# A change to a kernel

A Trainium2 kernel in raw Bass. Each change is traced through the code before it is run; then its result is given, and at the end why.

## The inputs

From the reference program:

~~~python
D_MODEL = 1024
BATCH = 1
SEQ = 1024
DEPTH = 1
DEC_BATCH = 8
DEC_SEQ = 1
PAST_LEN = 256
PAGE_SIZE = 128
RET_HEADS = 4
RET_DK = 128
RET_DV = 256
RET_CHUNK = 128
RET_QK = RET_HEADS * RET_DK
RET_V = RET_HEADS * RET_DV
ATT_GROUPS = ((128, 1), (512, 4), (2048, 16))
N_GROUPS = 3
HEADS_PER_GROUP = 4
ATT_HEADS = N_GROUPS * HEADS_PER_GROUP
HEAD_DIM = 64
ATT_BLOCK = 128
ATT_W = ATT_HEADS * HEAD_DIM
ATT_OUT = HEADS_PER_GROUP * HEAD_DIM
D_FF = -(-8 * D_MODEL // (3 * 256)) * 256
COL_SIZES = (RET_QK, RET_QK, RET_V, RET_V, ATT_W, ATT_W, ATT_W, D_MODEL, D_MODEL)
D_IN = 2 * RET_QK + 2 * RET_V + 3 * ATT_W + 2 * D_MODEL
RMS_EPS = 1e-6
GN_EPS = 1e-5
kernel_name = 'retention_dilated_attn_hybrid_step'
_drawn_inputs = setup_inputs
def setup_inputs(seed: int = 0) -> dict:
    key = jax.random.key(seed)
    ks = jax.random.split(key, 16)
    f32 = jnp.float32
    nrm = jax.random.normal
    wl = [min(w, PAST_LEN) for (w, _) in ATT_GROUPS]
    return {
        'x_prompt': nrm(ks[0], (BATCH, SEQ, D_MODEL), f32),
        'x_sample': nrm(ks[1], (DEC_BATCH, DEC_SEQ, D_MODEL), f32),
        'state_ret': nrm(ks[2], (DEPTH, DEC_BATCH, RET_HEADS, RET_DK, RET_DV), f32),
        'cache_kv_w128': nrm(ks[3], (DEPTH, DEC_BATCH, wl[0], 2, HEADS_PER_GROUP, HEAD_DIM), f32),
        'cache_kv_w512': nrm(ks[4], (DEPTH, DEC_BATCH, wl[1], 2, HEADS_PER_GROUP, HEAD_DIM), f32),
        'cache_kv_w2048': nrm(ks[5], (DEPTH, DEC_BATCH, wl[2], 2, HEADS_PER_GROUP, HEAD_DIM), f32),
        'norm_mix': 1.0 + 0.01 * nrm(ks[6], (DEPTH, D_MODEL), f32),
        'w_in': nrm(ks[7], (DEPTH, D_MODEL, D_IN), f32) * D_MODEL ** -0.5,
        'w_ret_branch': nrm(ks[8], (DEPTH, RET_V, D_MODEL), f32) * RET_V ** -0.5,
        'w_att_branch': nrm(ks[9], (DEPTH, ATT_OUT, D_MODEL), f32) * ATT_OUT ** -0.5,
        'w_out': nrm(ks[10], (DEPTH, D_MODEL, D_MODEL), f32) * D_MODEL ** -0.5,
        'norm_ffn': 1.0 + 0.01 * nrm(ks[11], (DEPTH, D_MODEL), f32),
        'w_gate_up': nrm(ks[12], (DEPTH, D_MODEL, 2 * D_FF), f32) * D_MODEL ** -0.5,
        'w_down': nrm(ks[13], (DEPTH, D_FF, D_MODEL), f32) * D_FF ** -0.5,
        'norm_final': 1.0 + 0.01 * nrm(ks[14], (D_MODEL,), f32),
    }
def setup_inputs(seed=0):
    import zlib
    import numpy as np
    out = dict(_drawn_inputs(seed))
    spreads = {}
    factors = {'norm_mix': 3.446, 'norm_ffn': 7.862, 'norm_final': 5.747}
    for name, (base, spread) in spreads.items():
        noise = np.random.default_rng([zlib.crc32(name.encode()), seed]).standard_normal(out[name].shape)
        drawn = base * np.exp(spread * noise) if base else spread * noise
        out[name] = __import__('jax').numpy.asarray(drawn.astype(out[name].dtype))
    for name, factor in factors.items():
        out[name] = (out[name] * factor).astype(out[name].dtype)
    return out
~~~

## The kernel

This version passes the check below. Parts that the changes do not touch are left out, as marked.

~~~python
from contextlib import ExitStack
import numpy as np
import concourse.bass as bass
from concourse import mybir
F32 = mybir.dt.float32
F32R = mybir.dt.float32r
ALU = mybir.AluOpType
ACT = mybir.ActivationFunctionType
AX_X = mybir.AxisListType.X
ds = bass.ds
P = 128
D = 1024
SEQ = 1024
SAMPLES = 8
TOKENS = SEQ + SAMPLES
PIECES = 3
PIECE = TOKENS // PIECES
KT = D // P
HEADS, DK, DV = 4, 128, 256
CHUNKS = SEQ // P
GROUPS = 3
DILATION = (1, 4, 16)
KEPT = (128, 512, 1024)
AH, HD = 4, 64
# ... lines 25 to 29 left out
KIND = 768
RMS_EPS, GN_EPS = 1e-6, 1e-5
MASKED = -1e30
ROWS_B1, ROWS_B2 = 64, 16
ROWS_B = ROWS_B1 + ROWS_B2 + GROUPS
S_ROWS = 64 + SAMPLES
OUT_ROW = AH * (HD + 2)
U_HEAD0 = 0
U_HEADS = 4
U_GROUP0 = U_HEADS + 6 * (HEADS - 1)
U_GATE3 = U_GROUP0 + 6
U_GATE0 = U_GATE3 + 2
# ... lines 42 to 49 stand in the diff
HALF, QUAD, KH = TOKENS // 2, TOKENS // 4, KT // 2
PAIRS_FF = D_FF // (2 * P)
# ... lines 52 to 62 left out
T_FREE1 = T_PREP1 + PREP[1]
T_PREV1 = T_FREE1 + 2 * TILE_TASKS
# ... lines 65 to 72 stand in the diff
RET_AT.update({(1, 0): 6, (1, 1): 7, (1, 2): 8, (1, 3): 9, (1, 5): 10, (1, 6): 11, (1, 7): 12, (2, 0): 13})
RET_AT.update({(2, 1 + j): 14 + j for j in range(7)})
RET_AT.update({(3, 0): 21, (3, 3): 22, (4, 4): 23, (4, 5): 24, (4, 6): 25, (4, 7): 26, (5, 1): 27})
TILE_AT = (1, 1, 5, 6, 8, 8)
# ... lines 77 to 83 stand in the diff
CONSTS = {}
_at = 0
# ... lines 86 to 90 left out
def tables():
# ... lines 92 to 101 left out
    parts = {
# ... lines 103 to 109 left out
    sa, sb = np.zeros((P, P)), np.zeros((P, ROWS_B))
# ... lines 111 to 118 left out
    for name, (at, n) in CONSTS.items():
# ... lines 120 to 130 left out
class Place:
    def __init__(self, first, per=0, turn=None):
        assert first % 2 == 0 and per % 2 == 0
        self.first, self.per, self.turn = first, per, turn
    def n(self, j):
        at = self.first + j
        return at if self.turn is None else self.turn * self.per + at
    def half(self, j):
        at = (self.first + j) // 2
        return at if self.turn is None else self.turn * (self.per // 2) + at
class Steps:
    def __init__(self, eng, sem):
        self.eng, self.sem, self.count, self.shift = eng, sem, 0, None
# ... lines 144 to 149 left out
        self.saved = (self.count, self.shift, per)
# ... lines 151 to 155 left out
def wait(eng, sem, value):
    if not isinstance(value, int) or value > 0:
        eng.wait_ge(sem, value)
def build(nc, a, out):
    ctx = ExitStack()
    with ctx:
        def sb(name, shape, dt=F32, stack=ctx):
            return stack.enter_context(nc.sbuf_tensor(name, shape, dt))
        def scratch(name, shape):
            return nc.dram_tensor(name, shape, F32, kind="Internal").ap()
        def sem(name):
            return ctx.enter_context(nc.semaphore(name))
        a_hi = sb("a_hi", [P, KT, TOKENS], F32R)
        with ExitStack() as s:
            gate_a = sb("gate_a", [P, 2, TOKENS], stack=s)
        a_lo = sb("a_lo", [P, KT, TOKENS], F32R)
        with ExitStack() as s:
            wide = sb("wide", [P, KT, TOKENS], stack=s)
        s_lo = sb("s_lo", [P, KT, TOKENS], F32R)
        with ExitStack() as s:
            w_raw = sb("w_raw", [P, 2, KT, P], stack=s)
            w_part = sb("w_part", [P, 2, 2, KT, P], F32R, stack=s)
# ... lines 178 to 182 left out
        def const(name, rows=P):
            at, n = CONSTS[name]
# ... lines 185 to 190 left out
        with ExitStack() as s:
            stage = sb("stage", [P, 2, TOKENS], stack=s)
# ... lines 193 to 215 left out
            with ExitStack() as r:
# ... lines 217 to 224 left out
                o_ext = sb("o_ext", [P, 2, 2, AH, HD + 2], stack=r)
        with ExitStack() as s:
# ... lines 227 to 237 stand in the diff
                        kv_a = sb("kv_a", [P, SAMPLES, 2, 4 * HD], stack=z)
                        kv_b = sb("kv_b", [ROWS_B, SAMPLES, 2, 4 * HD], stack=z)
                        s_score = sb("s_score", [P, 2, 32], stack=z)
                        s_prob = sb("s_prob", [32, P + ROWS_B], stack=z)
# ... lines 242 to 252 stand in the diff
        with ExitStack() as s:
            temp = sb("temp", [P, 2, TOKENS], stack=s)
# ... lines 255 to 267 left out
        with ExitStack() as s:
            unit_ps = [s.enter_context(nc.psum_tensor(f"unit_ps{g}", [P, PIECES, 512], F32)) for g in range(2)]
# ... lines 270 to 279 left out
        att_rows = scratch("att_rows", [GROUPS, SEQ, OUT_ROW])
        sample_rows = scratch("sample_rows", [3, SAMPLES, KIND])
# ... lines 282 to 292 left out
        merged = sem("merged")
        root = sem("root")
        rstd_ready = sem("rstd_ready")
        w_loaded = [sem(f"w_loaded{i}") for i in range(2)]
        w_high = sem("w_high")
        w_split = sem("w_split")
        unit_done = sem("unit_done")
        unit_free = [sem(f"unit_free{g}") for g in range(2)]
        task_done = [sem(f"task_done{b}") for b in range(2)]
        task_free = [sem(f"task_free{b}") for b in range(2)]
        a_ready = sem("a_ready")
        b_ready = sem("b_ready")
        dve_step = sem("dve_step")
        act_step = sem("act_step")
        silu_done = sem("silu_done")
# ... lines 308 to 313 left out
        spilled = [sem(f"spilled{i}") for i in range(2)]
        att_loaded = sem("att_loaded")
        window = sem("window")
        peak = sem("peak")
        exps = sem("exps")
        rows_stored = [sem(f"rows_stored{i}") for i in range(2)]
        v_stored = sem("v_stored")
        k_stored = [sem(f"k_stored{i}") for i in range(4)]
        qkv_loaded = sem("qkv_loaded")
        cache_loaded = sem("cache_loaded")
# ... lines 324 to 327 left out
        parts_loaded = sem("parts_loaded")
        mrg_dve = sem("mrg_dve")
        mrg_act = sem("mrg_act")
        gate_loaded = [sem(f"gate_loaded{i}") for i in range(2)]
        gate_a_loaded = [sem(f"gate_a_loaded{i}") for i in range(2)]
# ... lines 333 to 338 stand in the diff
        s_ready = sem("s_ready")
        pair_loaded = [sem(f"pair_loaded{i}") for i in range(2)]
# ... lines 341 to 357 left out
        w_in, w_ret, w_att, w_out, w_gu, w_down = (
# ... lines 359 to 362 left out
        def flat(ap):
            return ap.rearrange("p a b -> p (a b)")
        def pieces(ap):
            return ap.rearrange("p (n t) -> p n t", n=PIECES)
# ... lines 367 to 370 left out
        first, second = slice(0, HALF), slice(HALF, TOKENS)
# ... lines 372 to 381 left out
        def source(s, raw):
            return (raw[:, 0:KH, 0:P], raw[:, KH:KT, 0:P], mixed[:, 1], mixed[:, 0], mixed[:, 2], mixed[:, 3],
                    raw[:, KH:KT, P:2 * P])[s]
# ... lines 385 to 390 stand in the diff
            if g == 0:
                return ap[:, ds(t * P, tokens)]
# ... lines 393 to 398 left out
        def _(sp):
            def load(pl, j, kt, src):
                wait(sp, w_split, pl.n(j) - 1)
                sp.dma_start(w_raw[:, j % 2, 0:kt, :], src).then_inc(w_loaded[j % 2], 16)
# ... lines 403 to 422 left out
            sp.dma_start(flat(inner[:]), a["c_inner"]).then_inc(table_loaded, 16)
# ... lines 424 to 442 left out
            with sp.Fori(0, KT - 1) as m:
                gate_loads(Place(U_GATES, 2, m), m + 1)
            def gate_load(buffer, m, kind, loaded):
# ... lines 446 to 477 stand in the diff
            def pair_load(x, raw, t):
                sp.dma_start(raw[:], w_gu[:, :, ds(t * 2 * P + x * D_FF, 2 * P)]).then_inc(pair_loaded[x], 16)
            sp.wait_ge(x_spilled, 16)
            sp.wait_ge(unit_done, U_OUT)
            x_load(0)
            for m in range(KT):
                if m + 2 < KT:
                    load(Place(U_OUT), m + 2, KT, w_out[:, :, (m + 2) * P:(m + 3) * P])
                elif m + 2 == KT:
                    sp.wait_ge(w_split, U_DOWN)
                    pair_load(0, raw_a, 0)
                sp.wait_ge(unit_free[m % 2], Place(U_OUT).half(m) + 1)
# ... lines 490 to 495 left out
            sp.wait_ge(unit_done, U_DOWN)
            pair_load(1, raw_b, 0)
            def h_store(t):
                sp.wait_ge(h_done, t * 2 + 2)
                sp.dma_start(h_spill[ds(t * 2, 2)].rearrange("f p t -> p f t"), h_out[:]).then_inc(h_stored, 16)
# ... lines 501 to 546 left out
            sp.wait_ge(unit_done, U_FINAL)
# ... lines 548 to 558 left out
            sp.wait_ge(v_stored, 16 * GROUPS)
            for x in range(4):
                sp.wait_ge(k_stored[x], 16 * K_STORES[GROUPS][x])
            sp.wait_ge(smp_out, 16 * GROUPS)
        @block.gpsimd
# ... lines 564 to 570 stand in the diff
                pool.tensor_tensor(part[:, 0], raw, one, ALU.mult).then_inc(w_high, 1)
                pool.wait_ge(w_high, pl.n(j) + 1)
                pool.tensor_tensor(part[:, 1], raw, part[:, 0].bitcast(F32), ALU.subtract).then_inc(w_split, 1)
# ... lines 574 to 595 stand in the diff
                    split(Place(U_OUT + 2, 2, i), j, KT)
            def mix(t, x, i, minuend, subtrahend):
                pool.tensor_tensor(mixed[:, i], minuend, subtrahend, ALU.subtract).then_inc(mixed_ready, 1)
            def mixed_by(t, x, i):
                pool.wait_ge(mixed_ready, t * 8 + (4 * x + i + 1))
            def low(t, x, s, raw):
                pool.wait_ge(part_high, t * (2 * PRODUCTS) + (PRODUCTS * x + s + 1))
                pool.tensor_tensor(part_slot(s)[:, 1], source(s, raw), part_slot(s)[:, 0].bitcast(F32), ALU.subtract).then_inc(part_split, 1)
            def pair_weights(t, x, raw, begun=None):
# ... lines 605 to 607 left out
                if begun is not None:
                    low(t, x, 0, raw)
                    low(t, x, 1, raw)
                    pool.wait_ge(unit_done, begun)
# ... lines 612 to 633 left out
            for c, nf in enumerate(FF_CHUNKS):
                at = 2 if c == 0 else 0
                with pool.Fori(0, (KT - at) // 2) as i:
                    for j in range(2):
                        split(Place(U_DOWN + 8 * c + at, 2, i), j, nf)
# ... lines 639 to 647 stand in the diff
                    if between:
                        between(k)
                    if ready:
# ... lines 651 to 659 stand in the diff
            def begin(pl, j):
                wait(pe, task_free[j % 2], pl.half(j))
# ... lines 662 to 664 left out
            def taken(pl, j):
                pe.wait_ge(task_free[j % 2], pl.half(j) + 1)
# ... lines 667 to 672 left out
            for t in range(CHUNKS + 1):
                rows = P if t < CHUNKS else SAMPLES
# ... lines 675 to 769 left out
            def tile_scores(pl, nth, buf, prev, tiles):
# ... lines 771 to 773 left out
                for t in range(tiles):
                    for pair in range(2):
                        at = (2 * t + pair) * keys
                        for e in range(2):
                            half = slice(64 * e, 64 * e + 64)
# ... lines 779 to 788 left out
            def tile_values(pl, e, buf, prev, tiles, v_tiles):
                ps = begin(pl, 4 + e)
                for t in range(tiles):
                    for pair in range(2):
                        at, col = (2 * t + pair) * HD, (2 * pair + e) * HD
# ... lines 794 to 806 left out
            def beside(*args):
                def between(k):
# ... lines 809 to 818 left out
            with pe.Fori(0, 3) as i:
                for x in range(2):
                    up = Place(U_GROUPS + 2 * x, 4, i)
                    unit(up, 0, KT, a_hi, a_lo,
                         between=beside(Place(T_TILES0 + 6 * x, 12, i), i * 2 + (1 + x), (1 + x) % 2, True, 1,
# ... lines 824 to 828 left out
            for x in range(2):
                unit(Place(U_GATES + 2), x, KT, a_hi, a_lo,
                     between=beside(Place(T_FREE1 + 6 * x), 8 + x, x, False, 2, (2 * x, 2 * x + 1)))
            with pe.Fori(0, 2) as i:
                for x in range(2):
                    unit(Place(U_GATES + 4, 2, i), x, KT, a_hi, a_lo,
                         between=beside(Place(T_PREV1 + 6 * x, 12, i), i * 2 + (10 + x), x, True, 1,
                                        (i * 2 + x, i * 2 + (4 + x))))
            unit(Place(U_GATES + 8), 0, KT, a_hi, a_lo)
# ... lines 838 to 848 stand in the diff
                if j < 6:
                    for q in range(4 - 2 * (j % 2)):
# ... lines 851 to 872 left out
            def merge_task(j):
                if j == 0:
                    pe.wait_ge(mrg_dve, 2)
                ps = begin(Place(T_MERGE), j)
                for pair in range(2):
                    for q in range(2):
                        mm = pe.transpose(ps[:, (2 * pair + q) * P:(2 * pair + q + 1) * P],
                                          ao_tok[:, 2 * j + q, pair * P:(pair + 1) * P], ident)
                end(mm, j)
            def late_tasks(m):
                def between(k):
                    for j in range(T_NORM2 - T_SAMPLE):
# ... lines 885 to 900 stand in the diff
            def product(t, x, s, ready=None):
                ps = (z_ps[x], q_ps, z_ps[x], r_ps, z_ps[x], q_ps, r_ps)[s]
                more = s in (2, 4, 6)
                pe.wait_ge(part_split, t * (2 * PRODUCTS) + (PRODUCTS * x + s + 1))
                for k in range(KH):
                    if ready:
                        pe.wait_ge(ready[0], ready[1][k])
                    hi, lo = moving(s, k)
# ... lines 909 to 918 left out
            def pair(t, x, start=False):
                if start and x == 0:
                    pe.wait_ge(unit_free[0], U_DOWN // 2)
# ... lines 922 to 968 left out
        def _(act):
# ... lines 970 to 1104 left out
            def tile(pl, nth, buf, prev, tiles, dst, following):
                keys = 2 * P if prev else P
                for e in range(2):
                    act.wait_ge(peak, nth * 2 + (e + 1))
                    for x in range(tiles):
                        for pair in range(2):
                            s = probs[:, buf, e, (2 * x + pair) * keys:(2 * x + pair + 1) * keys]
                            o = o_ext[:, buf, x, 2 * pair + e, :]
                            ins = act.activation(s, s, ACT.Exp, bias=o[:, HD + 1:HD + 2], accum_out=o[:, HD:HD + 1])
                    ins.then_inc(exps, 1)
                if following:
                    following()
                for e in range(2):
                    ps = full(pl, 4 + e)[:, 0:tiles * 2 * HD].rearrange("p (x d) -> p x d", d=HD)
                    o = o_ext[:, buf, 0:tiles].rearrange("p x h d -> p (x h) d")[:, e::2, 0:HD]
                    empty(act.activation(o, ps, ACT.Copy), 4 + e)
                for e in range(2):
                    act.wait_ge(task_free[e], pl.half(4 + e) + 1)
                act.wait_ge(exps, nth * 2 + 2)
                act.dma_start(dst, o_ext[:, buf, 0:tiles].rearrange("p x h d -> p x (h d)")).then_inc(rows_stored[buf], 16)
# ... lines 1125 to 1169 left out
            gate(Place(U_GATES + 8), 1, 5)
            def high_part(k):
                act.activation(a_hi[:, k, :], wide[:, k, :], ACT.Copy).then_inc(a_high, 1)
# ... lines 1173 to 1180 stand in the diff
                     (lambda: windows(2, 2 * n + 2, (n + 1) % 2, False, 2)) if n < 3 else next_stage)
                if n < 3:
                    gate(Place(U_GATES + 10 + 2 * (n // 2)), n % 2, 6 + n // 2)
            pl = Place(T_SAMPLE)
            def sample_rows_out(j):
# ... lines 1186 to 1233 stand in the diff
            def row_high(m):
                act.wait_ge(a_raw, m + 1)
                c = first if m < KH else slice(0, TOKENS)
                act.activation(a_hi[:, m, c], wide[:, m, c], ACT.Copy).then_inc(a_high, 1)
            def square(m):
                act.wait_ge(unit_free[m % 2], Place(U_OUT).half(m) + 1)
                act.wait_ge(summed, m + 1)
                act.activation(temp[:, 1, :], temp[:, 0, :], ACT.Square).then_inc(squared, 1)
            def sums_high(k):
                act.wait_ge(s_raw, k + 1)
                act.activation(s2_hi[:, k, :], wide[:, k, first], ACT.Copy).then_inc(s_high, 1)
                act.activation(a_hi[:, k, second], wide[:, KH + k, second], ACT.Copy).then_inc(s_high, 1)
                act.activation(a_lo[:, k, second], wide[:, k, second], ACT.Copy).then_inc(s_high, 1)
            def part(t, x, s, free=True):
                raw = (raw_a, raw_b)[x]
# ... lines 1249 to 1253 left out
                act.activation(part_slot(s)[:, 0], source(s, raw), ACT.Copy).then_inc(part_high, 1)
# ... lines 1255 to 1339 left out
        def _(dve):
# ... lines 1341 to 1346 left out
            def take(pl, j):
                dve.wait_ge(unit_done, pl.n(j) + 1)
                return unit_out(j % 2)
# ... lines 1350 to 1496 left out
            def staged(pl, j, before):
                wait(dve, spilled[j % 2], before)
                scaled(pl, j, stage[:, j % 2, :])
# ... lines 1500 to 1505 left out
            def tile(pl, g, buf, prev, tiles, stored):
                wait(dve, rows_stored[buf], stored)
                keys = 2 * P if prev else P
                n = 2 * tiles
                for e in range(2):
                    ps = full(pl, e)[:, 0:n * keys]
                    s = probs[:, buf, e, 0:n * keys]
                    o = o_ext[:, buf, 0:tiles].rearrange("p x h d -> p (x h) d")[:, e::2, HD + 1:HD + 2]
                    if g == 2:
                        b = bias[:, 0:512].rearrange("p (e a k) -> p e a k", e=2, a=2)[:, e]
                    else:
                        b = bias[:].rearrange("p (e a k) -> p e a k", e=2, a=2)[:, e, :, 2 * P - keys:2 * P]
                    if tiles == 2:
                        b = b.unsqueeze(1).to_broadcast([P, 2, 2, P])
                        ps, sx = (y.rearrange("p (t a k) -> p t a k", t=2, a=2) for y in (ps, s))
                    else:
                        ps, sx = (y.rearrange("p (a k) -> p a k", a=2) for y in (ps, s))
                    empty(dve.tensor_tensor(sx, ps, b, ALU.add), e)
                    dve.wait_ge(task_free[e], pl.half(e) + 1)
                    dve.tensor_reduce(o, s.rearrange("p (x k) -> p x k", k=keys), AX_X, ALU.max, negate=True).then_inc(peak, 1)
                for e in range(2):
                    ps = full(pl, 2 + e)[:, 0:n * keys]
                    empty(dve.tensor_copy(probs_t[:, buf, e].rearrange("p x t -> p (x t)")[:, 0:n * keys], ps), 2 + e)
# ... lines 1529 to 1532 left out
            with dve.Fori(0, 3) as i:
# ... lines 1534 to 1537 left out
                dve.wait_ge(rows_stored[1], i * 16 + 16)
# ... lines 1539 to 1545 left out
            with dve.Fori(0, 2) as i:
                for x in range(2):
                    tile(Place(T_PREV1 + 6 * x, 12, i), 1, x, True, 1, i * 16 + 16 * 5)
                    staged(Place(U_GATES + 4, 2, i), x, i * 16 + 16 * 12)
# ... lines 1550 to 1562 stand in the diff
                q, kv, r = ((q_a, kv_a, P), (q_b, kv_b, ROWS_B))[x]
                step(dve.tensor_tensor(q[:], q[:], kv[:, :, 0, :], ALU.mult))
                step.settle()
                ins = dve.tensor_reduce(s_score[0:r, x, :], q[:].rearrange("p n (h d) -> p (n h) d", d=HD), AX_X, ALU.add)
                if x == 0:
                    step(ins)
# ... lines 1569 to 1575 stand in the diff
                empty(dve.scalar_tensor_tensor(out=s_prob[:, P:P + ROWS_B], in0=ps[0:32, P:P + ROWS_B], scalar=HD ** -0.5,
                                               in1=const("bias_sb", 32), op0=ALU.mult, op1=ALU.add), 6)
                dve.wait_ge(task_free[0], pl.half(6) + 1)
                dve.tensor_reduce(s_small[:, 0:1], s_prob[:], AX_X, ALU.max, negate=True).then_inc(smp_act, 1)
                dve.wait_ge(root, HEADS + 1)
                step(dve.reciprocal(s_small[:, 2:3], s_small[:, 1:2]))
# ... lines 1582 to 1590 stand in the diff
                    p = ps[0:r, 32 * x:32 * x + 32].rearrange("p (b c) -> p b c", c=AH).unsqueeze(1)
                    ins = dve.tensor_tensor(s_ptok[0:r, x].rearrange("p a (b c) -> p a b c", c=AH),
# ... lines 1593 to 1599 left out
                for part in range(2):
                    for pair in range(2):
                        for e in range(2):
                            half = slice(64 * e, 64 * e + 64)
                            src, hi = ps[half, pair, :, 2 * pair + e], ao_hi[half, pair, SEQ:TOKENS]
# ... lines 1605 to 1612 left out
            def merge_weights():
# ... lines 1614 to 1625 left out
                ins.then_inc(mrg_dve, 1)
                dve.wait_ge(mrg_act, 1)
# ... lines 1628 to 1635 left out
                for g in range(GROUPS):
                    step(dve.tensor_tensor(mrg[:, g, :], mrg[:, g, :], mrg[:, 7, :], ALU.mult))
                step.settle()
# ... lines 1639 to 1648 stand in the diff
                    else:
                        ins.then_inc(mrg_dve, 1)
            def merge_turned():
                for j in range(4):
                    ps = full(Place(T_MERGE), j)[:].rearrange("p (a t) -> p a t", a=2)
                    c = slice(2 * P * j, 2 * P * (j + 1))
# ... lines 1655 to 1688 stand in the diff
                dve.tensor_tensor(b_lo[:, m, :], wide[:, m, :], b_hi[:, m, :].bitcast(F32), ALU.subtract).then_inc(b_ready, 1)
            dve.memset(rstd[:], 0.0).then_inc(summed, 1)
            def part_low(out, raw, hi, done):
                dve.tensor_tensor(out, raw, hi.bitcast(F32), ALU.subtract).then_inc(done, 1)
            def add_square(m):
                dve.wait_ge(squared, m + (CHUNKS + 2))
                dve.wait_ge(summed, m + 1)
                dve.tensor_tensor(rstd[:], rstd[:], temp[:, 1, :], ALU.add).then_inc(summed, 1)
            def residual(m):
# ... lines 1698 to 1700 left out
                dve.tensor_tensor(pieces(x2), ps, pieces(x2), ALU.add).then_inc(unit_free[m % 2], 1)
                dve.wait_ge(unit_free[m % 2], Place(U_OUT).half(m) + 1)
                dve.tensor_scalar(wide[:, m, :], x2, gains[:, 1, m:m + 1], None, ALU.mult).then_inc(a_raw, 1)
# ... lines 1704 to 1807 left out
            def row_low(c, k):
                hi, lo = h_rows(c)
                dve.wait_ge(h_high, sum(FF_CHUNKS[:c]) + k + 1)
                part_low(lo[:, k, :], lo[:, k, :].bitcast(F32), hi[:, k, :], h_ready)
# ... lines 1812 to 1848 left out
    arrays, ins = {}, {}
# ... lines 1850 to 1852 left out
        np.stack([np.asarray(inputs[n])[0].reshape(KT, P).T for n in ("norm_mix", "norm_ffn")], 1))
# ... lines 1854 to 1861 left out
~~~

## The check

Each version is built for the chip and then run in the instruction-level simulator with its race detector on. The run must end, and the outputs must be finite and agree with the reference within bounds. A version can fail by a data race, a semaphore race, a deadlock, NaN or inf, wrong values, a read of memory that it has not written, or a refusal by the build. The simulator fills memory that was never written with NaN and refuses most reads of bytes that still belong to an earlier tile.

## Change 1, to the kernel above

~~~diff
--- before.py
+++ after.py
@@ -42,8 +42,7 @@
 U_GROUPS = U_GATE0 + 2
 U_GATES = U_GROUPS + 12
 U_BRANCH = U_GATES + 14
-U_ATT = U_BRANCH + 8
-U_OUT = U_ATT + 8
+U_OUT = U_BRANCH + 16
 U_DOWN = U_OUT + 8
 FF_CHUNKS = (8, 7, 7)
 U_FINAL = U_DOWN + 8 * len(FF_CHUNKS)
@@ -65,8 +64,9 @@
 T_PREP2 = T_PREV1 + 4 * TILE_TASKS
 T_FREE2 = T_PREP2 + PREP[2]
 T_SAMPLE = T_FREE2 + 4 * TILE_TASKS
-T_MERGE = T_SAMPLE + 10
-T_NORM2 = T_MERGE + 4
+T_MERGE = T_SAMPLE + 6
+T_OUTPUT = T_MERGE + 4
+T_NORM2 = T_OUTPUT + 4
 T_END = T_NORM2 + 4
 VT, VS, KT_, KS, SC, UP, OUT_, OUTER, OS, TURN, TS = 0, 4, 5, 7, 8, 10, 14, 18, 22, 23, 27
 RET_AT = {(0, 2 + j): j for j in range(6)}
@@ -77,7 +77,11 @@
 STEPS_HEAD = 29
 X_ROWS = 4
 X_NORM = ((0, 1, 2), (3, 4, 5), (6, 7), (8,))
-LATE_AT = ((0, 1), (0, 2), (0, 4), (0, 5), (0, 6), (0, 7), (3, 5), (4, 0), (4, 3), (4, 4), (7, 1), (7, 2), (7, 3), (7, 4))
+LATE_AT = ((0, 1), (0, 2), (0, 4), (0, 5), (0, 6), (0, 7), (3, 0), (3, 1), (3, 3), (3, 4), (5, 5), (6, 0), (6, 2), (6, 4))
+LAST_BRANCH = 11
+ATT_AT = (7, 8, 9, 10, 12, 13, 14, 15)
+NEAR = 6
+LOADS_SAVED = 3
 ATT_SLOT = 4
 POOL_LOW = 6
 K_STORES = ((0, 0, 0, 0), (0, 1, 0, 0), (1, 2, 0, 0), (2, 3, 1, 1))
@@ -227,11 +231,17 @@
             ao_hi = sb("ao_hi", [P, 2, TOKENS], F32R, stack=s)
             ao_lo = sb("ao_lo", [P, 2, TOKENS], F32R, stack=s)
             with ExitStack() as r:
+                skipped = sb("skipped", [P, KT + KT // 2, TOKENS], stack=r)
+                gate_near = sb("gate_near", [P, 2, TOKENS], stack=r)
                 gate_r = sb("gate_r", [P, 2, TOKENS], stack=r)
+            with ExitStack() as r:
                 with ExitStack() as q:
                     s_qkv_t = sb("s_qkv_t", [P, 18, SAMPLES], stack=q)
                     with ExitStack() as z:
                         s_qkv = sb("s_qkv", [SAMPLES, 3, KIND], stack=z)
+                        parts = sb("parts", [P, GROUPS, CHUNKS * AH, HD + 2], stack=z)
+                        ao_tok = sb("ao_tok", [P, CHUNKS, 4 * HD], stack=z)
+                        mrg = sb("mrg", [P, 8, CHUNKS * AH], stack=z)
                     with ExitStack() as z:
                         q_a = sb("q_a", [P, SAMPLES, 4 * HD], stack=z)
                         q_b = sb("q_b", [ROWS_B, SAMPLES, 4 * HD], stack=z)
@@ -242,11 +252,6 @@
                         s_ptok = sb("s_ptok", [P, 2, SAMPLES, 32], stack=z)
                         s_out = sb("s_out", [32, 4 * HD], stack=z)
                         s_small = sb("s_small", [32, 4], stack=z)
-                with ExitStack() as q:
-                    parts = sb("parts", [P, GROUPS, CHUNKS * AH, HD + 2], stack=q)
-                    ao_tok = sb("ao_tok", [P, CHUNKS, 4 * HD], stack=q)
-                    prod = sb("prod", [P, CHUNKS * AH, HD], stack=q)
-                    mrg = sb("mrg", [P, 8, CHUNKS * AH], stack=q)
             with ExitStack() as r:
                 b_hi = sb("b_hi", [P, KT, TOKENS], F32R, stack=r)
                 b_lo = sb("b_lo", [P, KT, TOKENS], F32R, stack=r)
@@ -333,6 +338,7 @@
         x_back = sem("x_back")
         x2_stored = sem("x2_stored")
         x2_back = [sem(f"x2_back{k}") for k in range(2)]
+        row_read = sem("row_read")
         a_raw = sem("a_raw")
         s_raw = sem("s_raw")
         s_high = sem("s_high")
@@ -385,6 +391,8 @@
         MIXED_BEFORE = (0, 0, 2, 1, 3, 4, 0)
         def last_sums():
             return h_out[:, 0, first], h_out[:, 0, second], h_out[:, 1, first], h_out[:, 1, second]
+        def gate_ring(m):
+            return gate_near[:, m % 2, :] if m < NEAR else gate_a[:, m % 2, :]
         def h_rows(c):
             return (a_hi, a_lo) if c % 2 == 0 else (b_hi, b_lo)
         def columns(ap, g, t, tokens=P):
@@ -446,32 +454,44 @@
                 sp.dma_start(buffer, gate_spill[ds(m * 2 + kind, 1)].rearrange("a p t -> p (a t)")).then_inc(loaded, 16)
             for m in range(2):
                 load(Place(U_BRANCH), m, KT, w_ret[:, :, m * P:(m + 1) * P])
+            def gate_r_load(m):
+                wait(sp, unit_free[m % 2], Place(U_BRANCH).half(m) if m > 1 else 0)
+                gate_load(gate_r[:, m % 2, :], m, 0, gate_loaded[m % 2])
+            def att_load(s, split):
+                sp.wait_ge(w_split, split)
+                sp.dma_start(w_raw[:, 1].rearrange("p (k m) n -> p k (m n)", k=2),
+                             w_att[:, :, 4 * P * s:4 * P * (s + 1)]).then_inc(w_loaded[1], 16)
+            def gate_a_load(m):
+                gate_load(gate_ring(m), m, 1, gate_a_loaded[m % 2])
             sp.wait_ge(spilled[0], 16 * 17)
-            sp.wait_ge(window, 18)
             for x in range(2):
-                gate_load(gate_r[:, x, :], x, 0, gate_loaded[x])
-            for m in range(2, KT):
+                sp.wait_ge(rows_stored[x], 16 * 9)
+            for m in range(2):
+                gate_r_load(m)
+            load(Place(U_BRANCH), 2, KT, w_ret[:, :, 2 * P:3 * P])
+            for m in range(3, KT - 1):
                 load(Place(U_BRANCH), m, KT, w_ret[:, :, m * P:(m + 1) * P])
-                if m > 2:
-                    sp.wait_ge(unit_free[(m - 1) % 2], Place(U_BRANCH).half(m - 1))
-                    gate_load(gate_r[:, (m - 1) % 2, :], m - 1, 0, gate_loaded[(m - 1) % 2])
-            sp.wait_ge(unit_free[1], Place(U_BRANCH).half(KT - 1))
-            gate_load(gate_r[:, 1, :], KT - 1, 0, gate_loaded[1])
-            for s in range(2):
-                sp.wait_ge(w_split, U_ATT - 1 + s)
-                for m in range(ATT_SLOT * s, ATT_SLOT * (s + 1)):
-                    at = 2 * (m % ATT_SLOT)
-                    sp.dma_start(w_raw[:, s, at:at + 2, :], w_att[:, :, m * P:(m + 1) * P]).then_inc(w_loaded[s], 16)
-            sp.wait_ge(w_split, U_ATT + ATT_SLOT)
-            sp.dma_start(w_raw[:, 0], w_out[:, :, 0:P]).then_inc(w_loaded[0], 16)
+                gate_r_load(m - 1)
+            att_load(0, U_BRANCH + 6)
+            gate_r_load(KT - 2)
+            sp.wait_ge(w_split, U_BRANCH + 7)
+            sp.dma_start(w_raw[:, 0], w_ret[:, :, (KT - 1) * P:KT * P]).then_inc(w_loaded[0], 16)
+            gate_r_load(KT - 1)
             sp.wait_ge(spilled[1], 16 * 17)
-            sp.wait_ge(unit_done, U_ATT)
-            for x in range(2):
-                gate_load(gate_a[:, x, :], x, 1, gate_a_loaded[x])
-            with sp.Fori(0, KT // 2 - 1) as i:
-                for x in range(2):
-                    sp.wait_ge(merged, i * 2 + (1 + x))
-                    gate_load(gate_a[:, x, :], i * 2 + (2 + x), 1, gate_a_loaded[x])
+            for b in range(2):
+                sp.wait_ge(task_free[b], T_NORM2 // 2)
+            for m in range(2):
+                gate_a_load(m)
+            att_load(1, U_BRANCH + 11)
+            for m in range(2, NEAR):
+                sp.wait_ge(merged, m - 1)
+                gate_a_load(m)
+                if m == 3:
+                    sp.wait_ge(w_split, U_BRANCH + 12)
+                    sp.dma_start(w_raw[:, 0], w_out[:, :, 0:P]).then_inc(w_loaded[0], 16)
+            sp.wait_ge(unit_done, U_BRANCH + LAST_BRANCH + 1)
+            for m in range(NEAR, KT):
+                gate_a_load(m)
             load(Place(U_OUT), 1, KT, w_out[:, :, P:2 * P])
             def x_load(m):
                 sp.dma_start(temp[:, 0, :], x_spill[m]).then_inc(x_back, 16)
@@ -564,7 +584,8 @@
         def _(pool):
             def split(pl, j, kt, replaced=None):
                 s = j % 2
-                pool.wait_ge(w_loaded[s], pl.half(j) * 16 + 16)
+                saved = LOADS_SAVED if pl.first >= U_OUT else 0
+                pool.wait_ge(w_loaded[s], pl.half(j) * 16 + 16 * (1 - saved))
                 wait(pool, unit_done, pl.n(j) - 1 if replaced is None else replaced)
                 raw, part = w_raw[:, s, 0:kt, :], w_part[:, s, :, 0:kt, :]
                 one = const("ones").unsqueeze(1).to_broadcast([P, kt, P])
@@ -574,22 +595,32 @@
             pool.wait_ge(const_loaded, 16)
             for j in range(2):
                 split(Place(0), j, KT)
-            with pool.Fori(0, (U_ATT - 2) // 2) as i:
+            with pool.Fori(0, (U_BRANCH + 4) // 2) as i:
                 for j in range(2):
                     split(Place(2, 2, i), j, KT)
-            for s in range(2):
-                pool.wait_ge(w_loaded[s], (U_ATT // 2 + ATT_SLOT) * 16)
-                pool.wait_ge(unit_done, U_ATT - 1 + s)
+            def split_raw(s, loads, done, units):
+                pool.wait_ge(w_loaded[s], 16 * loads)
+                pool.wait_ge(unit_done, done)
                 one = const("ones").unsqueeze(1).to_broadcast([P, KT, P])
                 raw, part = w_raw[:, s], w_part[:, s]
-                pool.tensor_tensor(part[:, 0], raw, one, ALU.mult).then_inc(w_high, ATT_SLOT)
-                pool.wait_ge(w_high, U_ATT + ATT_SLOT * (s + 1))
-                pool.tensor_tensor(part[:, 1], raw, part[:, 0].bitcast(F32), ALU.subtract).then_inc(w_split, ATT_SLOT)
-            for m in range(POOL_LOW):
-                if m == ATT_SLOT - 1:
-                    split(Place(U_OUT), 0, KT, U_ATT + ATT_SLOT)
+                pool.tensor_tensor(part[:, 0], raw, one, ALU.mult).then_inc(w_high, units[1] - units[0])
+                pool.wait_ge(w_high, units[1])
+                pool.tensor_tensor(part[:, 1], raw, part[:, 0].bitcast(F32), ALU.subtract).then_inc(w_split, units[1] - units[0])
+            def row_low(m):
                 pool.wait_ge(b_high, m + 1)
                 pool.tensor_tensor(b_lo[:, m, :], wide[:, m, :], b_hi[:, m, :].bitcast(F32), ALU.subtract).then_inc(b_ready, 1)
+            half = U_BRANCH // 2
+            split(Place(U_BRANCH), 6, KT)
+            split_raw(1, half + 4, U_BRANCH + 6, (U_BRANCH + 7, U_BRANCH + 11))
+            split_raw(0, half + 5, U_BRANCH + 7, (U_BRANCH + 11, U_BRANCH + 12))
+            for m in range(2):
+                row_low(m)
+            split_raw(1, half + 5, U_BRANCH + 11, (U_BRANCH + 12, U_BRANCH + 16))
+            for m in range(2, 4):
+                row_low(m)
+            split(Place(U_OUT), 0, KT, U_BRANCH + LAST_BRANCH + 1)
+            for m in range(4, POOL_LOW):
+                row_low(m)
             split(Place(U_OUT), 1, KT)
             with pool.Fori(0, KT // 2 - 1) as i:
                 for j in range(2):
@@ -639,9 +670,9 @@
         @block.tensor
         def _(pe):
             ident = const("ident")
-            def unit(pl, j, kt, hi, lo, ready=None, between=None, at=None):
+            def unit(pl, j, kt, hi, lo, ready=None, between=None, at=None, rows=False):
                 s = j % 2
-                slot, k0, weights = at or (s, 0, pl.n(j) + 1)
+                slot, k0, weights, by = at or (s, 0, pl.n(j) + 1, 1)
                 pe.wait_ge(w_split, weights)
                 wait(pe, unit_free[s], pl.half(j))
                 for k in range(kt):
@@ -651,9 +682,11 @@
                         pe.wait_ge(ready[0], ready[1] + k + 1)
                     for part, (w, x) in enumerate(((0, hi), (0, lo), (1, hi))):
                         for n in range(PIECES):
-                            mm = pe.matmul(unit_ps[s][:, n, 0:PIECE], w_part[:, slot, w, k0 + k, :],
+                            mm = pe.matmul(unit_ps[s][:, n, 0:PIECE], w_part[:, slot, w, k0 + by * k, :],
                                            x[:, k, n * PIECE:(n + 1) * PIECE],
                                            start=(k == 0 and part == 0), stop=(k == kt - 1 and part == 2))
+                    if rows and k < kt - 1:
+                        mm.then_inc(row_read, 1)
                 mm.then_inc(unit_done, 1)
                 if between:
                     between(kt)
@@ -838,11 +871,11 @@
             unit(Place(U_GATES + 8), 1, KT, a_hi, a_lo, between=preparing(Place(T_PREP2), 2))
             with pe.Fori(0, 2) as i:
                 for x in range(2):
-                    unit(Place(U_GATES + 10, 2, i), x, KT, a_hi, a_lo,
+                    unit(Place(U_GATES + 10, 2, i), x, KT, a_hi, a_lo, rows=True,
                          between=beside(Place(T_FREE2 + 6 * x, 12, i), i * 2 + (14 + x), x, False, 2,
                                         (i * 4 + 2 * x, i * 4 + (2 * x + 1))))
             def sample_task(j):
-                pl = Place(T_SAMPLE)
+                pl = Place(T_SAMPLE if j < 6 else T_OUTPUT - 6)
                 if j == 0:
                     pe.wait_ge(qkv_loaded, 16)
                 ps = begin(pl, j)
@@ -885,16 +918,22 @@
                         if LATE_AT[j] == (m, k):
                             if j < T_MERGE - T_SAMPLE:
                                 sample_task(j)
+                            elif j < T_OUTPUT - T_SAMPLE:
+                                merge_task(j - (T_MERGE - T_SAMPLE))
                             else:
-                                merge_task(j - (T_MERGE - T_SAMPLE))
+                                sample_task(j - 4)
                 return between
-            for m in range(KT):
+            def att_unit(m):
+                unit(Place(U_BRANCH), ATT_AT[m], 2, ao_hi, ao_lo, at=(1, m % 4, U_BRANCH + (11 if m < 4 else 16), 4))
+            for m in range(KT - 1):
                 unit(Place(U_BRANCH), m, KT, a_hi, a_lo, ready=(a_ready, KT) if m == 0 else None, between=late_tasks(m))
             for b in range(2):
                 pe.wait_ge(task_free[b], T_NORM2 // 2)
-            for m in range(KT):
-                slot = m // ATT_SLOT
-                unit(Place(U_ATT), m, 2, ao_hi, ao_lo, at=(slot, 2 * (m % ATT_SLOT), U_ATT + ATT_SLOT * (slot + 1)))
+            for m in range(4):
+                att_unit(m)
+            unit(Place(U_BRANCH), LAST_BRANCH, KT, a_hi, a_lo, at=(0, 0, U_BRANCH + 12, 1))
+            for m in range(4, KT):
+                att_unit(m)
             with pe.Fori(0, KT // 2) as i:
                 for j in range(2):
                     unit(Place(U_OUT, 2, i), j, KT, b_hi, b_lo, ready=(b_ready, 0))
@@ -1173,8 +1212,8 @@
             def next_stage():
                 act.wait_ge(window, 18)
                 act.dma_start(s_qkv_t[:], att_spill[:, :, SEQ:TOKENS].rearrange("a p t -> p a t")).then_inc(qkv_loaded, 16)
-                act.wait_ge(unit_done, U_BRANCH)
-                for k in range(2):
+                for k in range(KT - 1):
+                    act.wait_ge(row_read, 3 * (KT - 1) + k + 1)
                     high_part(k)
             for n in range(4):
                 tile(Place(T_FREE2 + 6 * n), 14 + n, n % 2, False, 2, rows2(2 * n),
@@ -1186,48 +1225,47 @@
                 ps = full(pl, j)
                 c, n = (0, 512) if j % 2 == 0 else (512, 256)
                 empty(act.activation(s_qkv[:, j // 2, c:c + n], ps[0:SAMPLES, 0:n], ACT.Copy), j)
-            for k in range(2, KT):
-                high_part(k)
-                if k == 3:
-                    act.wait_ge(v_stored, 16 * GROUPS)
-                    for x in range(4):
-                        act.wait_ge(k_stored[x], 16 * K_STORES[GROUPS][x])
-                    act.dma_start(kv_a[:], a["cache_kv_w128"][0].rearrange("n r c h d -> r n c (h d)")).then_inc(cache_loaded, 16)
-                    for name, by, r0, r1 in (("cache_kv_w512", 4, 0, ROWS_B1),
-                                             ("cache_kv_w2048", 16, ROWS_B1, ROWS_B1 + ROWS_B2)):
-                        rows = a[name][0].rearrange("n (r s) c h d -> r s n c (h d)", s=by)[:, 0]
-                        act.dma_start(kv_b[r0:r1], rows).then_inc(cache_loaded, 16)
-                if k >= 3:
-                    sample_rows_out(k - 3)
-            sample_rows_out(5)
+            act.wait_ge(unit_done, U_BRANCH)
+            high_part(KT - 1)
+            act.wait_ge(v_stored, 16 * GROUPS)
+            for x in range(4):
+                act.wait_ge(k_stored[x], 16 * K_STORES[GROUPS][x])
+            for x in range(2):
+                act.wait_ge(rows_stored[x], 16 * 9)
+            for g in range(GROUPS):
+                act.dma_start(parts[:, g].rearrange("p (t h) d -> p t (h d)", h=AH),
+                              att_rows[g].rearrange("(t p) d -> p t d", p=P)).then_inc(parts_loaded, 16)
+            for j in range(6):
+                sample_rows_out(j)
             for b in range(2):
                 act.wait_ge(task_free[b], pl.half(4 + b) + 1)
             act.dma_start(sample_rows.rearrange("a n c -> n a c"), s_qkv[:]).then_inc(rows_written, 16)
             for g in range(GROUPS):
                 act.dma_start(s_kv[g][0, :, 0].rearrange("n c h d -> n c (h d)"),
                               s_qkv[:, 1:3, g * 256:(g + 1) * 256]).then_inc(smp_out, 16)
+            act.wait_ge(mrg_dve, 1)
+            act.activation(mrg[:, 0:3, :], mrg[:, 0:3, :], ACT.Exp).then_inc(mrg_act, 1)
             gate(Place(U_GATES + 12), 1, 7)
             act.wait_ge(rows_written, 16)
             act.wait_ge(smp_out, 16 * GROUPS)
+            act.wait_ge(mrg_dve, 2)
             r2 = ROWS_B1 + ROWS_B2
+            by_group = sample_rows.rearrange("a n (g c) -> a g n c", g=GROUPS)
+            act.dma_start(kv_a[:], a["cache_kv_w128"][0].rearrange("n r c h d -> r n c (h d)")).then_inc(cache_loaded, 16)
             act.dma_start(q_a[:], sample_rows[0, :, 0:256].partition_broadcast(P)).then_inc(cache_loaded, 16)
             act.dma_start(q_b[0:ROWS_B1], sample_rows[0, :, 256:512].partition_broadcast(ROWS_B1)).then_inc(cache_loaded, 16)
             act.dma_start(q_b[ROWS_B1:r2], sample_rows[0, :, 512:768].partition_broadcast(ROWS_B2)).then_inc(cache_loaded, 16)
-            by_group = sample_rows.rearrange("a n (g c) -> a g n c", g=GROUPS)
             act.dma_start(q_b[r2:ROWS_B], by_group[0]).then_inc(cache_loaded, 16)
+            for b in range(2):
+                act.wait_ge(task_free[b], T_OUTPUT // 2)
+            for name, by, r0, r1 in (("cache_kv_w512", 4, 0, ROWS_B1),
+                                     ("cache_kv_w2048", 16, ROWS_B1, ROWS_B1 + ROWS_B2)):
+                rows = a[name][0].rearrange("n (r s) c h d -> r s n c (h d)", s=by)[:, 0]
+                act.dma_start(kv_b[r0:r1], rows).then_inc(cache_loaded, 16)
             for c in range(2):
                 act.dma_start(kv_b[r2:ROWS_B, :, c, :], by_group[1 + c]).then_inc(cache_loaded, 16)
             act.wait_ge(smp_act, 1)
             act.activation(s_prob[:], s_prob[:], ACT.Exp, bias=s_small[:, 0:1], accum_out=s_small[:, 1:2]).then_inc(root, 1)
-            for b in range(2):
-                act.wait_ge(task_free[b], T_MERGE // 2)
-            for x in range(2):
-                act.wait_ge(rows_stored[x], 16 * 9)
-            for g in range(GROUPS):
-                act.dma_start(parts[:, g].rearrange("p (t h) d -> p t (h d)", h=AH),
-                              att_rows[g].rearrange("(t p) d -> p t d", p=P)).then_inc(parts_loaded, 16)
-            act.wait_ge(mrg_dve, 1)
-            act.activation(mrg[:, 0:3, :], mrg[:, 0:3, :], ACT.Exp).then_inc(mrg_act, 1)
             for m in range(KT):
                 act.wait_ge(merged, m + 1)
                 act.activation(b_hi[:, m, :], wide[:, m, :], ACT.Copy).then_inc(b_high, 1)
@@ -1550,13 +1588,17 @@
             for j in range(2):
                 staged(Place(U_GATES + 8), j, 16 * 14)
             dve.wait_ge(att_loaded, 16 * 6)
-            with dve.Fori(0, 2) as i:
-                for x in range(2):
-                    tile(Place(T_FREE2 + 6 * x, 12, i), 2, x, False, 2, i * 16 + 16 * 7)
-                    staged(Place(U_GATES + 10, 2, i), x, i * 16 + 16 * 15)
-            for k in range(KT):
+            def branch_low(k):
                 dve.wait_ge(a_high, KT + k + 1)
                 dve.tensor_tensor(a_lo[:, k, :], wide[:, k, :], a_hi[:, k, :].bitcast(F32), ALU.subtract).then_inc(a_ready, 1)
+            for i in range(2):
+                for x in range(2):
+                    tile(Place(T_FREE2 + 12 * i + 6 * x), 2, x, False, 2, 16 * (7 + i))
+                    if (i, x) == (1, 1):
+                        for k in range(KT - 1):
+                            branch_low(k)
+                    staged(Place(U_GATES + 10 + 2 * i), x, 16 * (15 + i))
+            branch_low(KT - 1)
             def sample_products(x):
                 if x == 0:
                     dve.wait_ge(cache_loaded, 16 * 9)
@@ -1569,7 +1611,7 @@
                 else:
                     ins.then_inc(smp_dve, 1)
             def sample_scores():
-                pl = Place(T_SAMPLE)
+                pl = Place(T_OUTPUT - 6)
                 ps = full(pl, 6)
                 step(dve.scalar_tensor_tensor(out=s_prob[:, 0:P], in0=ps[0:32, 0:P], scalar=HD ** -0.5, in1=const("bias_sa", 32),
                                               op0=ALU.mult, op1=ALU.add))
@@ -1582,9 +1624,7 @@
                 step.settle()
                 dve.tensor_scalar(s_prob[:], s_prob[:], s_small[:, 2:3], None, ALU.mult).then_inc(smp_dve, 1)
             def sample_outputs():
-                pl = Place(T_SAMPLE)
-                for x in range(2):
-                    dve.wait_ge(rows_stored[x], 16 * 9)
+                pl = Place(T_OUTPUT - 6)
                 ps = full(pl, 7)
                 for x, r in enumerate((P, ROWS_B)):
                     own = const("eye8", r).rearrange("p (a b) -> p a b", a=SAMPLES).unsqueeze(3)
@@ -1639,10 +1679,11 @@
             def merge_group(g):
                 ao = ao_tok[:].rearrange("p t (h d) -> p (t h) d", d=HD)
                 by = mrg[:, g, :].unsqueeze(2).to_broadcast([P, CHUNKS * AH, HD])
-                step(dve.tensor_tensor(prod[:] if g else ao, parts[:, g, :, 0:HD], by, ALU.mult))
+                own = parts[:, g, :, 0:HD]
+                step(dve.tensor_tensor(own if g else ao, own, by, ALU.mult))
                 step.settle()
                 if g:
-                    ins = dve.tensor_tensor(ao, ao, prod[:], ALU.add)
+                    ins = dve.tensor_tensor(ao, ao, own, ALU.add)
                     if g == 1:
                         step(ins)
                         step.settle()
@@ -1655,34 +1696,41 @@
                     step(dve.tensor_copy(ao_hi[:, :, c], ps))
                     step.settle()
                     empty(dve.tensor_tensor(ao_lo[:, :, c], ps, ao_hi[:, :, c].bitcast(F32), ALU.subtract), j)
-            for m in range(KT):
+            def gated_branch(m, at):
                 x = m % 2
                 dve.wait_ge(gate_loaded[x], 16 * (m // 2 + 1))
-                dve.tensor_tensor(pieces(wide[:, m, :]), take(Place(U_BRANCH), m), pieces(gate_r[:, x, :]), ALU.mult)\
-                   .then_inc(unit_free[x], 1)
-                if m == 1:
-                    sample_products(0)
-                    sample_products(1)
-                elif m == 2:
-                    sample_scores()
-                    sample_outputs()
-                elif m == 4:
+                dve.tensor_tensor(pieces(wide[:, m, :]), take(Place(U_BRANCH), at), pieces(gate_r[:, x, :]), ALU.mult)\
+                   .then_inc(unit_free[at % 2], 1)
+                dve.wait_ge(unit_free[at % 2], Place(U_BRANCH).half(at) + 1)
+            def merge_branches(m):
+                at, x = ATT_AT[m], ATT_AT[m] % 2
+                ga, w = gate_ring(m), wide[:, m, :]
+                dve.wait_ge(gate_a_loaded[m % 2], 16 * (m // 2 + 1))
+                dve.tensor_tensor(pieces(ga), take(Place(U_BRANCH), at), pieces(ga), ALU.mult).then_inc(unit_free[x], 1)
+                dve.wait_ge(unit_free[x], Place(U_BRANCH).half(at) + 1)
+                dve.tensor_tensor(w, w, ga, ALU.add).then_inc(merged, 1)
+            for m in range(KT - 1):
+                gated_branch(m, m)
+                if m == 0:
                     merge_weights()
                     merge_group(0)
-                elif m == 5:
+                elif m == 1:
                     merge_group(1)
                     merge_group(2)
-                elif m == 6:
+                elif m == 2:
                     merge_turned()
-            def merge_branches(pl, x, m, nth):
-                ga, w = gate_a[:, x, :], flat(wide[:, ds(m, 1), :])
-                dve.wait_ge(gate_a_loaded[x], nth)
-                dve.tensor_tensor(pieces(ga), take(pl, x), pieces(ga), ALU.mult).then_inc(unit_free[x], 1)
-                dve.wait_ge(unit_free[x], pl.half(x) + 1)
-                dve.tensor_tensor(w, w, ga, ALU.add).then_inc(merged, 1)
-            with dve.Fori(0, KT // 2) as i:
-                for x in range(2):
-                    merge_branches(Place(U_ATT, 2, i), x, i * 2 + x, i * 16 + 16)
+                elif m == 3:
+                    sample_products(0)
+                elif m == 4:
+                    sample_products(1)
+                    sample_scores()
+                elif m == 5:
+                    sample_outputs()
+            for m in range(4):
+                merge_branches(m)
+            gated_branch(KT - 1, LAST_BRANCH)
+            for m in range(4, KT):
+                merge_branches(m)
             dve.wait_ge(b_ready, POOL_LOW)
             for m in range(POOL_LOW, KT):
                 dve.wait_ge(b_high, m + 1)
~~~

### Trace

1. Hunks in order.
 - Constants: U_ATT is gone and U_OUT is U_BRANCH+16. Tasks are renumbered: six sample, four merge, four output.
 - LATE_AT, ATT_AT, NEAR and LOADS_SAVED.
 - SBUF stack: `skipped`, `gate_near`; `parts`, `ao_tok`, `mrg` beside `s_qkv`; `prod` dropped.
 - Semaphore `row_read`; helper `gate_ring`.
 - SP: new order of weight and gate loads.
 - Pool: `split_raw`, `row_low`, load counts.
 - PE: `rows`, a fourth `at` field, interleaved attention units.
 - ACT: early `high_part`; `parts` loads and the merge Exp now precede the last `gate`.
 - DVE: `branch_low` pulled in; merge work now precedes the sample attention; `rows_stored` waits removed from `sample_outputs`.

2. Space. One row of TOKENS is 1032*4 = 4128 bytes. `skipped` is 12 rows = 49536, `gate_near` 8256, `gate_r` 8256, together 66048, exactly `b_hi`+`b_lo` (16 rows). So `gate_near` lies on `b_lo` rows 4 and 5, and `gate_r` on rows 6 and 7. No growth.

3. Does `gate_near` meet live data? The second `z` group starts at 576. `q_a` ends at 8768, `q_b` at 16960, `kv_a` at 33344, `kv_b` at 49728, and the small tensors end near 53916, inside `gate_near`. SP loads it only after `sp.wait_ge(task_free[b], T_NORM2 // 2)`, when the output tasks have been evacuated. `b_lo` row 4 is written after `b_high` 5, which follows `merged` 5, the last read of `gate_near[:, 0]`; row 5 follows likewise. Closed.

4. Do `kv_a` and `kv_b` overwrite merge data? `parts` is 9792..35136, `ao_tok` 35136..43328, `mrg` up to 44352. `kv_a` and the q loads follow `act.wait_ge(mrg_dve, 2)`, raised by the last `merge_group`. `kv_b`, which covers `ao_tok`, follows `task_free >= T_OUTPUT // 2`, after the merge transposes have read it. Those waits hold.

5. Weight counts, with half = U_BRANCH//2. Unit 6 is load half+4 on sem 0. The first attention load is half+4 on sem 1, w_ret 7 is half+5 on sem 0, the second attention load is half+5 on sem 1. U_OUT 0 expects half+8+1-3 = half+6, and so does U_OUT 1. `w_split` runs U+7, U+11, U+12, U+16. Slot 1 is rewritten after unit_done U+6 and U+11, slot 0 after U+7 and U+12. All agree with ATT_AT 7..10, branch 11, ATT_AT 12..15.

6. `at` indexing: slot 1, k0 = m%4, stride 4. The load view `(k m)` with k=2 puts column block m at index 4k+m, so the indices are m%4 and m%4+4. Correct.

7. Early `high_part`: the `rows` units number four with seven increments each, so the wait 21+k+1 names row k of the fourth unit. The increment sits on that row's last matmul, and the Trainium skill states that matmuls complete in program order. `a_lo` is rewritten after `a_high`. DVE writes `wide[:, 0]` only after its own `branch_low` reads. That place is safe.

8. Can the new order lock? Merge tasks at (3,0) need `mrg_dve` 2, given after `gated_branch(1)`. Score task 6 at (5,5) needs the products, done after units 3 and 4. While DVE stands in `sample_scores`, unit 5 needs unit_free from unit 3, already given. Task 8 at (6,2) needs `sample_outputs`, whose DVE code follows `gated_branch(5)`; unit 5 is finished by then. No cycle appears.

9. `merge_group` in place: `own` is multiplied into itself, then added after a settle. Same-address elementwise, and `parts` is not read again. Fine.

10. Which bytes does `ao_hi` share? `stage` is first in one `with ExitStack() as s:` at that indentation, and `ao_hi` first in the next one; both are [P, 2, TOKENS] fp32-sized. As the pads of step 2 show, closed stacks give back their addresses, so `ao_hi` pair 1 is `stage[:, 1]`. Who uses `stage[:, 1]` last? `staged(Place(U_GATES + 12), 1, ...)` writes it, then ACT's `gate(Place(U_GATES + 12), 1, 7)` processes it, and its spill raises `spilled[1]` to 16*17.

11. Is that ordered before the first write of `ao_hi`? Before the change the first write was in `sample_outputs`. It followed `dve.wait_ge(root, HEADS + 1)`, raised by an ACT Exp that stood after `gate(..., 1, 7)`. The merge came later still.

12. After the change ACT runs `act.wait_ge(mrg_dve, 1)`, Exp with `mrg_act`, and only then `gate(Place(U_GATES + 12), 1, 7)`. DVE runs `merge_weights` (waits `mrg_act` 1), the groups at m=0 and 1, then at m=2 `merge_turned`: `step(dve.tensor_copy(ao_hi[:, :, c], ps))` over columns 0..1023 of both pairs.

13. Does anything else tie gate 7 to `merge_turned`? Its PSUM comes from merge tasks that wait `mrg_dve` 2 and earlier task_free values. ACT's sample row copies precede the Exp. `gate_loaded` for m=0..2 rests on `spilled[0]` 17 and `rows_stored` 9, and weight loads rest on `w_split`. SP's visible `spilled[1]` 17 wait comes after every gate_r load. `root` HEADS + 1 is waited only in `sample_scores`, at m=4. No printed edge leaves gate 7 before DVE's m=2.

14. Could a hidden line close it? The body of `gate`, lines 1593 to 1599 and 1605 to 1612, and the head of `merge_weights` are left out. A wait inside `gate` or `sample_outputs` no longer precedes `merge_turned`. A wait on gate 7's spill at the head of `merge_weights`, before `mrg_dve` 1, would itself block ACT's Exp, and gate 7 stands behind that Exp.

15. Forecast. Counts, slots and task order agree. The early copies into `a_hi` are guarded. The outstanding fault is `merge_turned` writing `ao_hi` over `stage[:, 1]`, with no visible order after the last gate's ACT access and its spill. In time the gate probably finishes first, so values may be right, but the race detector would report two unordered accesses. The doubt lies in the left-out lines.

Verdict before the run: it fails with a data race (chance of passing: 36 in 100).

### Result

The version failed with a data race.

~~~text
RaceCondition: Single-core race (core 0)
WRITE(ao_hi) without proper synchronization with prior op READ(stage) that updates spilled1 to 272, but this WRITE only waited on spilled1 >= 256. The prior op is SDMA packets on HWDGE queue of Activation (qActDynamicHW) engines 0,1,2,3,4,5,6,7,8,9,10,11,12,13,14,15 (#89 on engine 0).
Prior Instruction I-7927 : ACT DMACopy wait:S[silu_done]>=24 out=[dt.float32@gate_spill_set+1981440:[[1032, 128], [1, 1032]]] in=[dt.float32@stage_set+1032:[[2064, 128], [1, 1032]]] queue=qActDynamicHW mode=Copy oob_is_err=True cce_op=AluOpType.bypass single_packet=False ant_dge_precooked=True  update:S[spilled1]+=16
Current Instruction I-9114 : DVE TensorCopy wait:S[task_done0]>=135 out=[dt.float32r@ao_hi_set:[[2064, 128], [1032, 2], [1, 256]]] in=[dt.float32@task_banks_set:[[1024, 128], [1, 512]]]  update:S[dve_step]++1
~~~

## Trying a fix

Step 12 found it: I-9114 is the `ao_hi` copy in `merge_turned`; I-7927 is gate 7's spill, whose read of `stage[:, 1]` raises `spilled1` to 272, while DVE had waited only for 256. DVE must wait for 16 * 17 on `spilled[1]` before that copy.

~~~diff
--- before.py
+++ after.py
@@ -1691,4 +1691,5 @@
                         ins.then_inc(mrg_dve, 1)
             def merge_turned():
+                dve.wait_ge(spilled[1], 16 * 17)
                 for j in range(4):
                     ps = full(Place(T_MERGE), j)[:].rearrange("p (a t) -> p a t", a=2)
~~~

The count 272 is the completion of the reported DMA, so every write of `ao_hi` now follows it. `stage[:, 0]` is already covered through `spilled[0]` and `gate_loaded`. The new wait should not lock: gate 7 stands behind the Exp, which needs only `mrg_dve` 1, given at m=0, and its unit was staged earlier. What remains is a later fault, in the sample buffers or the interleaved attention units, that the race hid. Chance of passing: 82 in 100.

The patched version failed with a semaphore race.

~~~text
SemaphoreRace: DVE (I-9203) waits for semaphore $163 gate_a_loaded0 >= 48, which can be met by SP (I-297) (incremented it to 48) and also by SP (I-301) (incremented it to 64): on hardware the wait may pass after either.
~~~

### A second try, on top of the first

The first patch holds: the race on `ao_hi` is gone, and a fault that it hid now shows. `gate_a_loaded0` counts 16 for each even row, so 48 is row 4 and 64 is row 6. DVE waits for 48 in `merge_branches(4)`. SP loads row 4 after `merged` 3, then waits only for unit_done U_BRANCH + LAST_BRANCH + 1 before row 6. That wait, set by change 1 through NEAR, protects the bytes of `gate_a` but follows neither DVE's wait nor the completion of row 4. Rows 5 and 7 slip alike on `gate_a_loaded[1]`. As long as a late load shares its semaphore with DVE's wait for 48, it must follow the counted increments or DVE's wait. An SP wait on the preceding count supplies the former, and keeps the early load into the separate ring, which a wait on `merged` would hold back.

~~~diff
--- before.py
+++ after.py
@@ -492,4 +492,5 @@
             sp.wait_ge(unit_done, U_BRANCH + LAST_BRANCH + 1)
             for m in range(NEAR, KT):
+                sp.wait_ge(gate_a_loaded[m % 2], 16 * (m // 2))
                 gate_a_load(m)
             load(Place(U_OUT), 1, KT, w_out[:, :, P:2 * P])
~~~

For m = 6 and 7 the added wait is 48, the three loads already issued on each semaphore, so row 6 or 7 raises it to 64 only after all counted increments. Those loads depend on nothing that SP issues later, so no lock arises. Rows 2 to 5 already follow `merged`, and the `gate_r` loads follow `unit_free`. The remaining risk is another fault further on, in the output units or left-out lines. Chance of passing: 85 in 100.

The patched version passed the check.

The runs confirm both waits together; the last wait was not tested alone, and the patched version was not run on a chip. It cures the count by making the late gate loads wait for earlier ones, giving up that overlap; `sp.wait_ge(merged, m - 1)` there would also serve. The last try's "waits only" is false: between rows 4 and 6, SP also takes `sp.wait_ge(merged, m - 1)` for row 5, which is 4.

## Why change 1 failed

Before the change, `sample_outputs` made the first write, after `dve.wait_ge(root, HEADS + 1)`, whose Exp followed the gate. That alone orders the spill DMA's issue, not its read of `stage[:, 1]`. The printed cover for the read is `dve.wait_ge(cache_loaded, 16 * 9)` in `sample_products`. That count includes the load of `q_a`, which ACT issued after the spill on the same queue. Both DMAs span 128 partitions and so use all 16 engines, and within one ring a later packet's write comes after an earlier packet's read. Change 1 puts that wait at m=3, after `merge_turned` at m=2.

The rule, from the Trainium skill's page "DMA: Bandwidth & Descriptors", is that only the full completion increment shows that a DMA is finished.

The second fault falls under the same page's rule on DMAs in flight that share one semaphore: engine completions of the later load can fill the count of the earlier one.

A chip can be harmed: an early copy would let the spill carry attention values as gates.

The trace in hindsight. Steps 10 to 13 decided it and hold. The message settles the doubt left in step 14.

Two gaps remain. Step 11 leans on `root`, which orders the spill's issue but not its read, and does not name the `cache_loaded` wait that covered the read before the change. The trace also never examined `gate_a_loaded`, whose loads 6 and 7 followed neither the arrival of loads 4 and 5 nor DVE's waits for them.

To carry over. When a change moves the first write of a buffer that reuses a staging buffer's bytes, find what orders the last spill's read before the new first write. That can be a wait on the spill's full count, or on the full count of a later DMA whose writes follow that read in the same rings; an edge that orders only the spill's issue is not enough. When it moves loads that share a counting semaphore, check that each follows either the wait on the earlier count or the increments which that wait counts.
